# A change to a kernel

A Trainium2 kernel in raw Bass. Each change is traced through the code before it is run; then its result is given, and at the end why.

## The inputs

From the reference program:

~~~python
D_MODEL = 1024
BATCH = 1
SEQ = 256
DEPTH = 1
DEC_BATCH = 1
DEC_SEQ = 256
PAST_LEN = 128
N_MOD = 6
D_SGU = D_MODEL
CHUNK = 128
SGU_HEADS = D_SGU // 128
SGU_HEAD_DIM = D_SGU // SGU_HEADS
D_POOL = D_MODEL
POOL_WINDOWS = (2, 4, 8, 16)
POOL_GROUPS = len(POOL_WINDOWS)
POOL_GROUP_DIM = D_POOL // POOL_GROUPS
N_BRANCH = 2
D_IN = 2 * D_SGU + D_POOL + N_BRANCH * D_MODEL
N_GROUPS = 4
EXPERTS_PER_GROUP = 8
N_EXPERTS = N_GROUPS * EXPERTS_PER_GROUP
TOP_K = 2
D_EXPERT = D_MODEL // 2
EXPERT_BLOCK = 128
ALPHA = (2.0 * DEPTH) ** 0.25
BETA = (8.0 * DEPTH) ** -0.25
LN_EPS = 1e-5
kernel_name = "hybrid_sgu_pool_hmoe_encoder"
_drawn_inputs = setup_inputs
def setup_inputs(seed: int = 0) -> dict:
    key = jax.random.key(seed)
    ks = jax.random.split(key, 32)
    def nrm(k, shape, scale):
        return jax.random.normal(k, shape, jnp.float32) * scale
    L, D = DEPTH, D_MODEL
    return {
        "x_prompt": nrm(ks[0], (BATCH, SEQ, D), 1.0),
        "x_sample": nrm(ks[1], (DEC_BATCH, DEC_SEQ, D), 1.0),
        "c_prompt": nrm(ks[2], (BATCH, D), 1.0),
        "c_sample": nrm(ks[3], (DEC_BATCH, D), 1.0),
        "w_mod": nrm(ks[4], (L, D, N_MOD * D), 0.5 * D ** -0.5),
        "b_mod": nrm(ks[5], (L, N_MOD * D), 0.01),
        "w_in": nrm(ks[6], (L, D, D_IN), D ** -0.5),
        "b_in": nrm(ks[7], (L, D_IN), 0.01),
        "w_spatial": nrm(ks[8], (L, SGU_HEADS, CHUNK, CHUNK), CHUNK ** -0.5),
        "b_spatial": 1.0 + nrm(ks[9], (L, SGU_HEADS, CHUNK), 0.1),
        "sgu_g": 1.0 + nrm(ks[10], (L, D_SGU), 0.05),
        "sgu_b": nrm(ks[11], (L, D_SGU), 0.01),
        "w_pool": nrm(ks[12], (L, POOL_GROUPS, POOL_GROUP_DIM, POOL_GROUP_DIM), POOL_GROUP_DIM ** -0.5),
        "pool_scale": 1.0 + nrm(ks[13], (L, D_POOL), 0.05),
        "w_branch_a": nrm(ks[14], (L, D_SGU, D), D_SGU ** -0.5),
        "w_branch_b": nrm(ks[15], (L, D_POOL, D), D_POOL ** -0.5),
        "w_out": nrm(ks[16], (L, D, D), BETA * D ** -0.5),
        "ln1_g": 1.0 + nrm(ks[17], (L, D), 0.05),
        "ln1_b": nrm(ks[18], (L, D), 0.01),
        "w_router_group": nrm(ks[19], (L, D, N_GROUPS), D ** -0.5),
        "b_router_group": nrm(ks[20], (L, N_GROUPS), 0.01),
        "w_router_expert": nrm(ks[21], (L, D, N_EXPERTS), D ** -0.5),
        "b_router_expert": nrm(ks[22], (L, N_EXPERTS), 0.01),
        "w_exp_gate": nrm(ks[23], (L, N_EXPERTS, D, D_EXPERT), D ** -0.5),
        "w_exp_up": nrm(ks[24], (L, N_EXPERTS, D, D_EXPERT), D ** -0.5),
        "w_exp_down": nrm(ks[25], (L, N_EXPERTS, D_EXPERT, D), BETA * D_EXPERT ** -0.5),
        "ln2_g": 1.0 + nrm(ks[26], (L, D), 0.05),
        "ln2_b": nrm(ks[27], (L, D), 0.01),
    }
def setup_inputs(seed=0):
    import zlib
    import numpy as np
    out = dict(_drawn_inputs(seed))
    spreads = {}
    factors = {'b_mod': 8.0,
     'b_in': 8.0,
     'b_spatial': 8.0,
     'sgu_g': 22.994,
     'sgu_b': 64.0,
     'pool_scale': 8.0,
     'ln1_b': 5.219,
     'b_router_group': 57.491,
     'b_router_expert': 51.264,
     'ln2_b': 6.241}
    for name, (base, spread) in spreads.items():
        noise = np.random.default_rng([zlib.crc32(name.encode()), seed]).standard_normal(out[name].shape)
        drawn = base * np.exp(spread * noise) if base else spread * noise
        out[name] = __import__('jax').numpy.asarray(drawn.astype(out[name].dtype))
    for name, factor in factors.items():
        out[name] = (out[name] * factor).astype(out[name].dtype)
    return out
~~~

## The kernel

This version passes the check below. Parts that the changes do not touch are left out, as marked.

~~~python
import concourse.bass as bass
from concourse import mybir
from contextlib import ExitStack
D = 1024
REQ = 2
SEQ = 256
TOK = REQ * SEQ
KC = D // 128
TILES = TOK // 128
HALF = 64
D_IN = 5 * D
NEXP = 32
NGRP = 4
EPG = NEXP // NGRP
DE = D // 2
FC = DE // 128
CAP = 64
ASSIGN = 2 * TOK
FURTHER = ASSIGN // CAP
# ... lines 20 to 26 left out
SEG_V, SEG_P, SEG_GB, SEG_WB, SEG_U, SEG_GA, SEG_WA, SEG_WO = range(8)
# ... lines 28 to 31 left out
def hybrid_encoder(nc, x_prompt, x_sample, c_prompt, c_sample, w_mod, b_mod, w_in, b_in, w_spatial,
# ... lines 33 to 41 left out
    with ctx:
# ... lines 43 to 47 left out
        K = 1024
        SLOT = 48 * K
        R0 = 3 * SLOT
        S0 = R0 + 16 * K
        gate_w = [at(f"gate_w{s}", [128, KC, DE], f32, s * SLOT) for s in range(3)]
        up_w = [at(f"up_w{s}", [128, KC, DE], f32, s * SLOT + 16 * K) for s in range(3)]
# ... lines 54 to 111 left out
        n0 = at("n0", [128, NEXP], f32, P0 + 128)
# ... lines 113 to 129 left out
        h2 = [at(f"h2_{i}", [128, KC, 128], f32, T0 + o) for i, o in enumerate((12288, 16384, 20480, 8192))]
# ... lines 131 to 138 left out
        both = at("both", [128, TILES + 1, NEXP], bf16, Q0 + 1760)
# ... lines 140 to 149 left out
        x_t = at("x_t", [128, 5, 4, CAP], f32, T0 + 24576)
        x_rows = at("x_rows", [128, 512], f32, T0 + 29696)
        hid_t = at("hid_t", [128, FC, CAP], f32, T0 + 31744)
        sel = at("sel", [128, TILES, 2, CAP], f32r, T0 + 32768)
        slot_of = at("slot_of", [128, NEXP, TILES], f32, T0 + 34816)
        hid_t_x = at("hid_t_x", [128, FC, CAP], f32, T0 + 35840)
        sg_hid = at("sg_hid", [128, DE], f32, T0 + 36864)
        sel_x = at("sel_x", [128, TILES, 2, CAP], f32r, T0 + 36864)
# ... lines 158 to 161 left out
        B = [ctx.enter_context(nc.psum_tensor(f"bank{i}", [128, 512], f32)) for i in range(8)]
# ... lines 163 to 247 left out
        dve_h2lo = sem("dve_h2lo")
# ... lines 249 to 255 left out
        e_gu = [sem(f"e_gu{s}") for s in range(3)]
# ... lines 257 to 260 left out
        m_sem = {n: sem("e_" + n) for n in ("sl", "xs", "xr", "xtr", "xt", "gum", "silu", "hid", "htr", "ht", "ym", "yo")}
        x_sem = {n: sem("x_" + n) for n in ("sl", "xs", "xr", "xtr", "xt", "gum", "silu", "hid", "htr", "ht", "ym", "yo")}
# ... lines 263 to 267 left out
        dve_gx = sem("dve_gx")
# ... lines 269 to 287 left out
        def win_cols(seg, unit):
            first = {SEG_U: 0, SEG_V: D, SEG_P: 2 * D, SEG_GA: 3 * D, SEG_GB: 4 * D}[seg] + 512 * unit
# ... lines 290 to 304 left out
        def _(sp):
# ... lines 306 to 326 left out
            def load_gate_up(e, s):
                if isinstance(e, int) and e == NEXP - 1:
                    for chunks, loaded in ((slice(0, KC // 2), e_half), (slice(KC // 2, KC), e_gu[s])):
                        sp.dma_start(gate_w[s][:, chunks, :], gate_src(w_exp_gate, e)[:, chunks, :]).then_inc(loaded, 16)
                        sp.dma_start(up_w[s][:, chunks, :], gate_src(w_exp_up, e)[:, chunks, :]).then_inc(loaded, 16)
                    return
                sp.dma_start(gate_w[s][:, :, :], gate_src(w_exp_gate, e)).then_inc(e_gu[s], 16)
                sp.dma_start(up_w[s][:, :, :], gate_src(w_exp_up, e)).then_inc(e_gu[s], 16)
# ... lines 335 to 345 left out
            def next_gate_up(e, s):
# ... lines 347 to 349 left out
                sp.wait_ge(x_sem["gum"], done + 1)
                sp.sem_inc(sp_go, 1)
                load_gate_up(e, s)
            def next_down(e, d):
# ... lines 354 to 356 left out
                sp.wait_ge(x_sem["ym"], done + 1)
# ... lines 358 to 372 left out
            last = TILES - 1
            sp.dma_start(y_prompt[0, HALF * last:HALF * last + HALF, :], y_second[last][0:HALF, :]).then_inc(s_out, 16)
            sp.wait_ge(s_out, 32 * TILES)
        @block.gpsimd
        def _(pool):
# ... lines 378 to 403 left out
            for n in range(8):
# ... lines 405 to 420 left out
                for r in range(REQ):
                    edges.append((src[:, r, 8 - w // 2:8], C_EDGE + 16 * g, w // 2))
                    if w > 2:
                        first = 8 - w // 2 + SEQ - w // 2 + 1
# ... lines 425 to 462 left out
            def store(y, turn, done, rows):
                row = turn * CAP
                pool.dma_start(round_y[bass.ds(row, rows), 0:512], y[0:rows, :]).then_inc(done, 16)
                pool.dma_start(round_y[bass.ds(row, rows), 512:1024], y[64:64 + rows, :]).then_inc(done, 16)
            def turns_of(e):
                more = pool.value_load(tab[0:1, 0, bass.ds(e, 1)], min_val=0, max_val=7)
                first = pool.value_load(tab[0:1, 1, bass.ds(e, 1)], min_val=0, max_val=FURTHER)
                return more, first
            def further_rounds(e, more, first):
                def store_further(r):
                    turn = pool.snap(e + 1 + first + r)
                    pool.wait_ge(x_sem["yo"], first + r + 2)
                    pool.sem_inc(pool_go, 1)
                    store(yout_x, turn, x_st, CAP)
                with pool.If(more > 0):
                    with pool.Fori(0, more) as r:
                        store_further(r)
            def expert(e, s):
                more, first = turns_of(e)
                turn = pool.snap(first + e)
                pool.wait_ge(m_sem["yo"], e + 1)
# ... lines 484 to 510 left out
        def _(pe):
            def mm(out, lhsT, rhs, start=True, stop=True):
                return pe.matmul(out, lhsT, rhs, start=start, stop=stop, skip_group_check=True)
# ... lines 514 to 525 left out
            for i in range(TILES):
# ... lines 527 to 529 left out
                for kc in range(KC):
                    bank = B[2 * (i % 2) + kc // 4]
# ... lines 532 to 585 left out
            def pooled(g):
# ... lines 587 to 594 left out
                for o in range(2):
                    cols = slice(128 * o, 128 * o + 128)
# ... lines 597 to 628 left out
            for n in range(8):
# ... lines 630 to 633 left out
                for c in range(TILES):
                    x = mm(MX[n % 2][:, 128 * c:128 * c + 128], v_nat[:, c, 128 * n:128 * n + 128], ws_t[:, n, :])
# ... lines 636 to 646 left out
            def out_half(i, c):
                bank = B[2 * (i % 2) + c]
                tokens = slice(128 * i, 128 * i + 128)
                if i >= 2:
                    pe.wait_ge(dve_gated, 2 * (i - 2) + c + 1)
                for kc in range(KC):
# ... lines 653 to 659 left out
                    mm(bank[:, :], h_hi[:, kc, tokens], lo, start=(kc == 0), stop=False)
                    mm(bank[:, :], h_hi[:, kc, tokens], hi, start=False, stop=False)
                    x = mm(bank[:, :], h_lo[:, kc, tokens], hi, start=False, stop=(kc == KC - 1))
# ... lines 663 to 671 left out
            def h2_transposes(i, banks):
                if i < 2:
                    pe.wait_ge(act_h2, i + 1)
                    by_chunk = h2[i]
# ... lines 676 to 678 left out
                for hb in range(2):
                    for k in range(4):
                        x = pe.transpose(banks[hb][:, 128 * k:128 * k + 128], by_chunk[:, 4 * hb + k, :], ident)
                    x.then_inc(pe_rt, 1)
            def logits(i):
                for kc in range(KC):
                    if kc == 4 and i == TILES - 1:
                        pe.wait_ge(dve_h2t, 1)
                    elif kc % 4 == 0:
                        pe.wait_ge(act_rt, 2 * i + kc // 4 + 1)
                    x = mm(B[6][:, 64 * i:64 * i + NGRP + NEXP], h2_t[i % 2][:, kc, :], wr[:, kc, :], start=(kc == 0), stop=(kc == KC - 1))
                x.then_inc(pe_lg, 1)
            def keep_clock(n):
                for _ in range(n):
                    mm(B[7][:, :], ident, cst[:, 0:512])
            h2_transposes(0, (B[4], B[5]))
            pe.wait_ge(dve_gated, 6)
# ... lines 696 to 709 stand in the diff
                for c in range(2):
                    j = 2 + c
                    x = mm(bank[64 * c:64 * c + 64, :], cst[32 * j:32 * j + 2, C_SEL + 64 * r:C_SEL + 64 * r + 64], modrow[32 * j:32 * j + 2, 2, :])
            x.then_inc(pe_lg, 1)
            keep_clock(1)
            pe.wait_ge(dve_rt, 1)
            before, every, nothing, first_half = (before_m[:, j, :] for j in range(4))
            behind, ahead = request_m[:, 0, :], request_m[:, 1, :]
            def count(first, last, lhsT, src, start=False, stop=False):
                w = last - first + 1
                return mm(B[7][:, NEXP * first:NEXP * (last + 1)], lhsT,
# ... lines 721 to 723 left out
            for back in range(1, TILES):
                count(back, 3, behind, 1)
                count(0, 3 - back, ahead, 1 + back)
            for i in range(TILES):
                x = count(4, 4, every, 1 + i, stop=(i == TILES - 1))
            x.then_inc(pe_lg, 1)
# ... lines 730 to 740 stand in the diff
                    for piece in (h2_hi, h2_lo):
# ... lines 742 to 757 stand in the diff
                view = hd[CAP:128, :].rearrange("c (p f) -> c f p", f=FC)
                for fc in range(FC):
                    x = pe.transpose(bank[:, CAP * fc:CAP * fc + CAP], view[:, fc, :], ident[CAP:128, CAP:128])
                x.then_inc(sm["htr"], 1)
            def down(ht, d, bank, chunks):
                for fc in chunks:
                    mm(bank[0:CAP, :], ht[:, fc, :], down_w[d][:, fc, 0:512], start=(fc == 0), stop=(fc == FC - 1))
                    x = mm(bank[CAP:128, :], ht[:, fc, :], down_w[d][:, fc, 512:1024], start=(fc == 0), stop=(fc == FC - 1))
                return x
            def expert(e, last=False, turns=None):
                s, d, a = e % 3, e % 2, e % 2
                loaded = 32 * (e // 3 + 1)
                if last:
# ... lines 771 to 778 stand in the diff
                        x = pe.transpose(B[2][:, 128 * i:128 * i + 128], sel_last[:, i, :, :].rearrange("p a c -> p (a c)"), ident)
# ... lines 780 to 801 stand in the diff
                    pe.wait_ge(act_rt, 2 * TILES + 1)
                else:
# ... lines 804 to 826 stand in the diff
                    gate_up(x_t_x, s, B[4], x_sem)
                    pe.wait_ge(x_sem["hid"], turns + 1)
                    h_transposes(sg_hid, B[7], x_sem)
                    pe.wait_ge(x_sem["ht"], turns + 1)
# ... lines 831 to 837 stand in the diff
            def last_rows(i):
                for c in range(2):
                    rows = slice(CAP * c, CAP * c + CAP)
                    x = mm(sums[i][c][:, :], last_t[rows, i, :], yout[1][rows, :], start=False, stop=True)
# ... lines 842 to 850 stand in the diff
                expert(e)
            last_turns = turns_of(NEXP - 1)
            allx = pe.value_load(tab[0:1, 1, NEXP:NEXP + 1], min_val=0, max_val=FURTHER)
            expert(30)
            expert(31, last=True, turns=last_turns)
            pe.wait_ge(act_res, 1)
# ... lines 857 to 859 left out
            pe.wait_ge(m_sem["yo"], NEXP)
# ... lines 861 to 864 left out
            pe.wait_ge(x_sem["yo"], allx + 1)
            for i in (2, 3):
# ... lines 867 to 869 left out
                for j, y in enumerate((y_first, y_second)):
                    for c in range(2):
                        mm(sums[i][c][:, :], scaling[:, j, i - 2, :], y[i][:, 512 * c:512 * c + 512], start=False, stop=False)
                last_rows(i)
        @block.scalar
        def _(act):
            def copy(out, in_, scale=1.0):
                return act.activation(out, in_, ACT.Copy, scale=scale)
            def split_hi(b):
# ... lines 879 to 884 left out
                copy(w_hi[b % 2][:, :, :], raw[:, u % 2, :, 128 * (b % 4):128 * (b % 4) + 128]).then_inc(act_whi, 1)
# ... lines 886 to 895 left out
            for i in range(TILES):
                act.wait_ge(pe_xt, i + 1)
                for hb in range(2):
                    copy(n_t[:, 4 * hb:4 * hb + 4, 128 * i:128 * i + 128],
                         B[2 * (i % 2) + hb][:, :].rearrange("p (k n) -> p k n", k=4)).then_inc(act_nt, 1)
            split_hi(0)
            split_hi(1)
            for kc in H_ORDER:
# ... lines 904 to 908 left out
                elif kc in H_POOL:
                    act.wait_ge(pool_aff, H_POOL.index(kc) + 1)
                    x = copy(h_hi[:, kc, :], h32[:, kc, :])
                else:
                    act.wait_ge(dve_aff, H_VECTOR.index(kc) + 2)
                    x = copy(h_hi[:, kc, :], h32[:, kc, :])
# ... lines 915 to 928 left out
            def d_high(n):
# ... lines 930 to 932 left out
                copy(d_hi[:, n % 2, :], d32[n % 2][:, :]).then_inc(act_dhi, 1)
            def pool_w_high(g):
# ... lines 935 to 937 left out
                copy(wp_hi[:, :, :], wp_raw[:, g, :, :]).then_inc(act_wphi, 1)
            def pool_evac(g):
                for o in range(2):
# ... lines 941 to 946 left out
                    copy(a_hi[:, 2 * g + o, :], g32[o][:, :]).then_inc(act_phi, 1)
# ... lines 948 to 985 left out
            def a_high(n):
                act.wait_ge(dve_a, n + 1)
                copy(a_hi[:, n, :], d32[n % 2][:, :]).then_inc(act_ahi, 1)
# ... lines 989 to 1001 left out
            def wo_high(c, j):
                act.wait_ge(s_w[c], 16 * 8)
                copy(wo_hi[c][j][:, :, :], raw[:, c, 2 * j:2 * j + 2, :]).then_inc(act_wohi, 1)
            for n in range(8):
# ... lines 1006 to 1012 left out
                copy(h_hi[:, n, :].rearrange("p (i r q) -> p r i q", i=TILES, r=REQ),
                     d32[n % 2][:, :].rearrange("p (r i q) -> p r i q", i=TILES, r=REQ)).then_inc(act_mhi, 1)
                if n == 2:
                    act.wait_ge(s_xres, 32)
                    copy(res[:, :, :], res[:, :, :], scale=ALPHA).then_inc(act_alpha, 1)
# ... lines 1018 to 1026 left out
            def deviation2(i):
                act.wait_ge(dve_mean, 2 * i + 3)
                act.activation(squares1[:, :], res[:, i, :], ACT.Square, bias=rs[:, 2, i:i + 1], accum_out=rs[:, 3, i:i + 1]).then_inc(act_sq, 1)
                act.wait_ge(act_sq, 5 + 4 * i)
                act.activation(rs[:, 4, i:i + 1], rs[:, 3, i:i + 1], ACT.Sqrt, bias=eps_col[:, :], scale=1.0 / D).then_inc(act_sq, 1)
            def h2_columns(i, hb, banks):
                act.wait_ge(pe_rt, 2 * i + hb + 1)
                if i >= 2:
                    act.wait_ge(pe_lg, i - 1)
                copy(h2_t[i % 2][:, 4 * hb:4 * hb + 4, :], banks[hb][:, :].rearrange("p (k n) -> p k n", k=4)).then_inc(act_rt, 1)
            def chunk_order(i):
                act.wait_ge(dve_h2, i + 1)
                copy(h2[i][:, :, :], z_row[i % 2][:, :].rearrange("t (p k) -> t k p", k=KC)).then_inc(act_h2, 1)
            for i in range(TILES - 1):
                deviation1(i)
# ... lines 1042 to 1055 stand in the diff
            act.wait_ge(pe_lg, TILES + 1)
            copy(gate2_half[0][:, :], B[5][:, :])
            copy(gate2_half[1][:, :], B[1][:, :]).then_inc(act_rt, 1)
            act.wait_ge(dve_st, 3)
            act.activation(q1[:, 2:6, :].rearrange("p k i -> p (k i)"), q1[:, 6:10, :].rearrange("p k i -> p (k i)"), ACT.Exp).then_inc(act_rt, 1)
            act.wait_ge(dve_st, 4)
            act.activation(q1[:, 12, :], q1[:, 11, :], ACT.Exp).then_inc(act_rt, 1)
# ... lines 1063 to 1071 stand in the diff
                act.activation(sgb[0:CAP, :], bank[0:CAP, :], ACT.Silu).then_inc(sm["silu"], 1)
            def hid_columns(sm, bank, ht, n):
                act.wait_ge(sm["htr"], n + 1)
                copy(ht[:, :, :].rearrange("p f c -> p (f c)"), bank[:, 0:FC * CAP]).then_inc(sm["ht"], 1)
            act.sem_inc(x_sem["yo"], 1)
            def turns_of(e):
                more = act.value_load(tab[0:1, 0, bass.ds(e, 1)], min_val=0, max_val=7)
                first = act.value_load(tab[0:1, 1, bass.ds(e, 1)], min_val=0, max_val=FURTHER)
                return more, first
            def further_rounds(more, first):
                with act.If(more > 0):
                    with act.Fori(0, more) as r:
                        turns = act.snap(first + r)
                        act.wait_ge(x_sem["xs"], turns + 1)
                        copy(x_rows_x[0:CAP, :], B[6][0:CAP, :])
                        copy(x_rows_x[CAP:128, :], B[7][CAP:128, :]).then_inc(x_sem["xr"], 1)
                        gate_silu(x_sem, B[4], sg_hid, turns, 1)
                        hid_columns(x_sem, B[7], hid_t_x, turns)
            def expert(e, turns=None):
                if e == 0:
# ... lines 1092 to 1098 stand in the diff
                    act.wait_ge(pe_sel, 1)
                    copy(last_t[:, :, :].rearrange("p i n -> p (i n)"), B[2][:, :]).then_inc(act_sel, 1)
                hid_columns(m_sem, B[3], hid_t, e)
                if e == 0:
# ... lines 1103 to 1110 stand in the diff
            last_turns = turns_of(NEXP - 1)
            expert(30)
            expert(31, turns=last_turns)
            act.activation(fin[:, 4, 0:1], eps_col[:, :], ACT.Sqrt).then_inc(act_sq, 1)
            def second_scaled(i):
                act.wait_ge(f_g[i], 32)
                copy(y_second[i][:, :], y_second[i][:, :], scale=route_w[:, 1, i:i + 1]).then_inc(f_s, 1)
# ... lines 1118 to 1144 left out
            last = TILES - 1
            act.dma_start(y_sample[0, HALF * last:HALF * last + HALF, :], y_second[last][HALF:128, :]).then_inc(s_out, 16)
        @block.vector
        def _(dve):
# ... lines 1149 to 1153 left out
            def rstd(first, w):
                c = slice(first, first + w)
# ... lines 1156 to 1164 left out
            def stats(src, i):
                for hb in range(2):
                    ch.did(dve.bn_stats(st[:, i, hb, :], src[:, 512 * hb:512 * hb + 512]))
# ... lines 1168 to 1177 left out
            for i in range(TILES):
                dve.tensor_scalar(xin[:, i, :], xin[:, i, :], mv[:, i, 0:1], rs[:, 2, i:i + 1],
                                  ALU.subtract, ALU.mult).then_inc(dve_n, 1)
# ... lines 1181 to 1184 left out
            def split_lo(b):
# ... lines 1186 to 1188 left out
                dve.tensor_tensor(w_lo[par][:, :, :], raw[:, u % 2, :, 128 * (b % 4):128 * (b % 4) + 128],
                                  w_hi[par][:, :, :].bitcast(f32), ALU.subtract).then_inc(dve_wlo, 1)
# ... lines 1191 to 1205 left out
            def h_low(done, kc):
# ... lines 1207 to 1211 left out
                dve.tensor_tensor(h_lo[:, kc, :], h32[:, kc, :], h_hi[:, kc, :].bitcast(f32), ALU.subtract).then_inc(dve_hlo, 1)
# ... lines 1213 to 1231 left out
            def centred(n):
# ... lines 1233 to 1238 left out
                dve.scalar_tensor_tensor(out=d32[n % 2][:, :].rearrange("p (r s) -> p r s", r=REQ),
                                         in0=wsum[(g + 1) % 2][:, :, 8 - w // 2:8 - w // 2 + SEQ], scalar=1.0 / w,
                                         in1=zpad[n % 2][:, :, 8:8 + SEQ], op0=ALU.mult, op1=ALU.subtract).then_inc(dve_d, 1)
            def d_low(n):
                dve.wait_ge(act_dhi, n + 1)
                dve.tensor_tensor(d_lo[:, n % 2, :], d32[n % 2][:, :], d_hi[:, n % 2, :].bitcast(f32), ALU.subtract).then_inc(dve_dlo, 1)
            def pool_w_low(g):
                dve.wait_ge(act_wphi, g + 1)
                dve.tensor_tensor(wp_lo[:, :, :], wp_raw[:, g, :, :], wp_hi[:, :, :].bitcast(f32), ALU.subtract).then_inc(dve_wplo, 1)
            def pool_low(g):
                for o in range(2):
                    dve.wait_ge(act_phi, 2 * g + o + 1)
                    dve.tensor_tensor(a_lo[:, 2 * g + o, :], g32[o][:, :], a_hi[:, 2 * g + o, :].bitcast(f32),
                                      ALU.subtract).then_inc(dve_plo, 1)
# ... lines 1253 to 1273 left out
            for n in range(8):
# ... lines 1275 to 1284 left out
                if n == 3:
                    dve.wait_ge(dve_row, 2)
                    for j in range(2):
                        rows = modrow[32 * j:32 * j + 2, 2, :]
# ... lines 1289 to 1309 left out
            def a_low(n):
                dve.wait_ge(act_ahi, n + 1)
                dve.tensor_tensor(a_lo[:, n, :], d32[n % 2][:, :], a_hi[:, n, :].bitcast(f32), ALU.subtract).then_inc(dve_alo, 1)
# ... lines 1313 to 1330 left out
            def wo_low(c, j):
                dve.wait_ge(act_wohi, 4 * c + j + 1)
                dve.tensor_tensor(wo_lo[c][:, 2 * j:2 * j + 2, :], raw[:, c, 2 * j:2 * j + 2, :],
                                  wo_hi[c][j][:, :, :].bitcast(f32), ALU.subtract).then_inc(dve_wolo, 1)
            def by_tile(row):
                return row.rearrange("p (i r q) -> p r i q", i=TILES, r=REQ)
            for n in range(8):
# ... lines 1338 to 1353 left out
                dve.tensor_tensor(by_tile(h_lo[:, n, :]), d32[n % 2][:, :].rearrange("p (r i q) -> p r i q", i=TILES, r=REQ),
                                  by_tile(h_hi[:, n, :]).bitcast(f32), ALU.subtract).then_inc(dve_mlo, 1)
# ... lines 1356 to 1427 left out
            link(dve.tensor_tensor(lg[:, :, :], B[6][:, 0:256].rearrange("p (i n) -> p i n", i=TILES)[:, :, 0:NL],
                                   br_bc[:, :].rearrange("p (a n) -> p a n", a=1).broadcast_to([128, TILES, NL]), ALU.add))
            def iota(w):
                return cst[:, C_IOTA:C_IOTA + w].rearrange("p (a n) -> p a n", a=1).broadcast_to([128, TILES, w])
            def col(k, w):
                return q1[:, k, :].rearrange("p (i a) -> p i a", a=1).broadcast_to([128, TILES, w])
# ... lines 1434 to 1442 left out
            dve.tensor_tensor(q1[:, 6:10, :].rearrange("p g i -> p i g"), lgg, col(0, NGRP), ALU.subtract).then_inc(dve_st, 1)
            link(dve.tensor_tensor(seltmp[:, :, :, :], lg[:, :, NGRP:].rearrange("p i (g e) -> p i g e", g=NGRP),
                                   oh_g.rearrange("p i (g a) -> p i g a", a=1).broadcast_to([128, TILES, NGRP, EPG]), ALU.mult))
# ... lines 1446 to 1449 left out
            def by_group(oh):
                return oh[:, :, :].rearrange("p i (a e) -> p i a e", a=1).broadcast_to([128, TILES, NGRP, EPG])
            group = oh_g.rearrange("p i (g a) -> p i g a", a=1).broadcast_to([128, TILES, NGRP, EPG])
            link(dve.tensor_tensor(q[3][:, :, :], q[4][:, :, :], q[6][:, :, :], ALU.add))
            dve.tensor_tensor(both[:, 1:, :].rearrange("p i (g e) -> p i g e", g=NGRP), group, by_group(q[3]), ALU.mult).then_inc(dve_rt, 1)
            dve.tensor_tensor(q1[:, 11, :], q1[:, 13, :], q1[:, 10, :], ALU.subtract).then_inc(dve_st, 1)
            for j, oh in enumerate((q[4], q[6])):
# ... lines 1457 to 1460 left out
            def slots_by_tile(w):
                return slots[:, :].rearrange("p (a n) -> p a n", a=1).broadcast_to([128, w, CAP])
            def chosen_pair(out, columns):
                return dve.tensor_tensor(out[:, :, :, :],
                                         slots[:, :].rearrange("p (i a s) -> p i a s", i=1, a=1).broadcast_to([128, TILES, 2, CAP]),
                                         columns.rearrange("p a (i s) -> p i a s", s=1).broadcast_to([128, TILES, 2, CAP]), ALU.is_equal)
            def chosen_rows(out, column):
                return dve.tensor_tensor(out, slots_by_tile(TILES),
                                         slot_of[:, column, :].rearrange("p (i a) -> p i a", a=1).broadcast_to([128, TILES, CAP]), ALU.is_equal)
            link(dve.scalar_tensor_tensor(out=slot_of[:, :, :], in0=B[7][:, 0:NEXP * TILES].rearrange("p (i n) -> p n i", i=TILES), scalar=1.0,
                                          in1=both[:, 1:, :].rearrange("p i n -> p n i"), op0=ALU.add, op1=ALU.mult))
            for a in range(2):
                chosen_rows(sel[:, :, a, :], a).then_inc(m_sem["sl"], 1)
            def positions(first_rows, out):
                link(dve.tensor_tensor(place[:, :, :], B[7][:, 0:NEXP * TILES].rearrange("p (i n) -> p i n", i=TILES),
                                       first_rows.rearrange("p (a n) -> p a n", a=1).broadcast_to([128, TILES, NEXP]), ALU.add))
                link(dve.tensor_tensor(prod[:, :, :, :], onehot[:, :, :, :],
                                       place[:, :, :].rearrange("p (a i) n -> p a i n", a=1).broadcast_to([128, 2, TILES, NEXP]), ALU.mult))
# ... lines 1479 to 1491 left out
            link(dve.tensor_scalar(further, cnt, float(CAP), None, ALU.is_gt))
            for k in range(2, TOK // CAP):
                link(dve.scalar_tensor_tensor(out=further, in0=cnt, scalar=float(CAP * k), in1=further, op0=ALU.is_gt, op1=ALU.add))
            link(dve.tensor_copy(tab[0:1, 0, 0:NEXP], further[0:1, :]))
            link(dve.tensor_tensor_scan(upto, ones[:, 0:NEXP], further, 0.0, ALU.mult, ALU.add))
            link(dve.tensor_tensor(earlier, upto, further, ALU.subtract))
# ... lines 1498 to 1501 left out
            link(dve.tensor_scalar(earlier, earlier, float(CAP), None, ALU.mult))
            dve.wait_ge(pe_lg, TILES + 3)
            ch.did(dve.tensor_scalar(n0[:, :], B[6][:, 256:256 + NEXP], slot_p[:, 0:1], None, ALU.subtract))
            positions(earlier, pos_y).then_inc(dve_rt, 1)
            def columns_in(xt, bank):
                return dve.tensor_copy(xt, bank[:, :].rearrange("p (k c s) -> p c k s", k=4, c=2))
            def gate_of_slots(out, first_sem, count, of_first, of_second):
                dve.wait_ge(first_sem, count)
                dve.tensor_scalar(out[:, :], gate2_half[1][:, :], of_second, None, ALU.mult).then_inc(first_sem, 1)
                dve.wait_ge(first_sem, count + 1)
                dve.scalar_tensor_tensor(out=out[:, :], in0=gate2_half[0][:, :], scalar=of_first, in1=out[:, :],
                                         op0=ALU.mult, op1=ALU.add).then_inc(first_sem, 1)
                dve.wait_ge(first_sem, count + 2)
            def turns_of(e):
# ... lines 1516 to 1531 stand in the diff
                        gate_of_slots(yout_x, dve_gx, 6 * turns + 4, side[:, 0, 3:4], side[:, 1, 3:4])
                        dve.wait_ge(x_sem["xtr"], turns + 1)
                        columns_in(x_t_x[:, :, :, :], B[6]).then_inc(x_sem["xt"], 1)
                        dve.wait_ge(x_sem["silu"], turns + 1)
                        dve.tensor_tensor(sg_hid[CAP:128, :], B[4][CAP:128, :], sg_hid[0:CAP, :], ALU.mult).then_inc(x_sem["hid"], 1)
                        dve.wait_ge(x_sem["ym"], turns + 2)
                        dve.tensor_tensor(yout_x[:, :], B[5][:, :], yout_x[:, :], ALU.mult).then_inc(x_sem["yo"], 1)
            def first_chunks(count):
                dve.wait_ge(m_sem["xtr"], count)
                columns_in(x_t[:, 0:5:4, :, :], B[2]).then_inc(m_sem["xt"], 1)
            def last_chunks(count, bank):
                dve.wait_ge(m_sem["xt"], count - 1)
                dve.tensor_copy(x_t[:, 2, :, :], x_t[:, 4, :, :])
                dve.wait_ge(m_sem["xtr"], count)
                columns_in(x_t[:, 1:4:2, :, :], bank).then_inc(m_sem["xt"], 1)
            def next_pair(first):
                if first < NEXP:
                    chosen_pair(sel, slot_of[:, first:first + 2, :]).then_inc(m_sem["sl"], 1)
            def expert(e, turns=None):
# ... lines 1551 to 1557 left out
                else:
                    dve.wait_ge(m_sem["yo"], e)
                if s == 0:
                    w = min(3, NEXP - e)
                    dve.tensor_scalar(side[:, 0, 0:w], n0[:, e:e + w], -0.5, None, ALU.is_gt).then_inc(dve_g, 1)
                    dve.tensor_scalar(side[:, 1, 0:w], n0[:, e:e + w], -0.5, None, ALU.is_le).then_inc(dve_g, 1)
# ... lines 1564 to 1588 stand in the diff
            expert(30)
            chosen_rows(is_last[:, :, :], NEXP - 1).then_inc(dve_sel, 1)
            dve.wait_ge(dve_sel, 1)
            dve.tensor_tensor(sel_last[:, :, :, :], is_last[:, :, :].rearrange("p i (a c) -> p i a c", a=1).broadcast_to([128, TILES, 2, CAP]),
                              w_last[:, :].rearrange("p (i a c) -> p i a c", a=1, c=1).broadcast_to([128, TILES, 2, CAP]), ALU.mult).then_inc(dve_sel, 1)
            for j in range(2):
# ... lines 1595 to 1646 left out
            expert(31, turns=last_turns)
# ... lines 1648 to 1700 left out
~~~

## The check

Each version is built for the chip and then run in the instruction-level simulator with its race detector on. The run must end, and the outputs must be finite and agree with the reference within bounds. A version can fail by a data race, a semaphore race, a deadlock, NaN or inf, wrong values, a read of memory that it has not written, or a refusal by the build. The simulator fills memory that was never written with NaN and refuses most reads of bytes that still belong to an earlier tile.

## Change 1, to the kernel above

~~~diff
--- before.py
+++ after.py
@@ -696,14 +696,12 @@
             h2_transposes(1, (B[0], B[1]))
             pe.wait_ge(dve_gated, 8)
             h2_transposes(2, (B[2], B[3]))
-            keep_clock(1)
             logits(0)
             keep_clock(1)
             logits(1)
-            keep_clock(1)
+            logits(2)
             pe.wait_ge(act_rt, 2)
             h2_transposes(3, (B[4], B[5]))
-            logits(2)
             logits(3)
             keep_clock(2)
             for r, bank in enumerate((B[5], B[1])):
@@ -730,11 +728,12 @@
             for i in range(TILES):
                 x = mm(B[6][:, 256:256 + NEXP], first_half, both[:, 1 + i, :], start=(i == 0), stop=(i == TILES - 1))
             x.then_inc(pe_lg, 1)
-            def selected_alone(a, bank):
+            def selected_alone(a, bank, chunks):
+                cols = slice(128 * chunks.start, 128 * chunks.stop)
                 for i in range(TILES):
                     for c in range(2):
-                        x = mm(bank[CAP * c:CAP * c + CAP, :], sel[:, i, a, :].bitcast(f32), h2[i][:, 4 * c:4 * c + 4, :].rearrange("p k n -> p (k n)"),
-                               start=(i == 0), stop=(i == TILES - 1))
+                        piece = h2[i][:, 4 * c + chunks.start:4 * c + chunks.stop, :].rearrange("p k n -> p (k n)")
+                        x = mm(bank[CAP * c:CAP * c + CAP, cols], sel[:, i, a, :].bitcast(f32), piece, start=(i == 0), stop=(i == TILES - 1))
                 return x
             def selected(chosen, bank, c):
                 for i in range(TILES):
@@ -742,16 +741,16 @@
                         x = mm(bank[:, :], chosen[:, i, :, :].rearrange("p a s -> p (a s)"), piece[i][:, 4 * c:4 * c + 4, :].rearrange("p k n -> p (k n)"),
                                start=(i == 0 and piece is h2_hi), stop=(i == TILES - 1 and piece is h2_lo))
                 return x
-            def x_transposes(rows, bank):
-                for k in range(4):
+            def x_transposes(rows, bank, chunks=range(4)):
+                for k in chunks:
                     x = pe.transpose(bank[:, 128 * k:128 * k + 128], rows[:, 128 * k:128 * k + 128], ident)
                 return x
-            def gate_up(xt, s, bank, sm, halves=None):
-                for kc in range(KC):
-                    if halves is not None and kc == KC // 2:
+            def gate_up(xt, s, bank, sm, halves=None, order=range(KC)):
+                for n, kc in enumerate(order):
+                    if halves is not None and n == KC // 2:
                         pe.wait_ge(*halves)
-                    mm(bank[0:CAP, :], xt[:, kc // 4, kc % 4, :], gate_w[s][:, kc, :], start=(kc == 0), stop=(kc == KC - 1))
-                    x = mm(bank[CAP:128, :], xt[:, kc // 4, kc % 4, :], up_w[s][:, kc, :], start=(kc == 0), stop=(kc == KC - 1))
+                    mm(bank[0:CAP, :], xt[:, kc // 4, kc % 4, :], gate_w[s][:, kc, :], start=(n == 0), stop=(n == KC - 1))
+                    x = mm(bank[CAP:128, :], xt[:, kc // 4, kc % 4, :], up_w[s][:, kc, :], start=(n == 0), stop=(n == KC - 1))
                 x.then_inc(sm["gum"], 1)
             def h_transposes(hd, bank, sm):
                 pe.sem_inc(pe_go, 1)
@@ -771,8 +770,13 @@
                     pe.wait_ge(e_half, 32)
                 else:
                     pe.wait_ge(e_gu[s], loaded)
-                pe.wait_ge(m_sem["xt"], e + 1 if e < 2 else e - a + 2)
-                gate_up(x_t[:, 2 * a:2 * a + 2, :, :], s, B[0], m_sem, halves=(e_gu[s], loaded) if last else None)
+                if e == 0:
+                    pe.wait_ge(m_sem["xt"], 1)
+                    gate_up(x_t[:, 0:2, :, :], s, B[0], m_sem, halves=(m_sem["xt"], 2), order=(0, 1, 4, 5, 2, 3, 6, 7))
+                else:
+                    pe.wait_ge(m_sem["xt"], 3 if e == 1 else e - a + 3)
+                    gate_up(x_t[:, 2 * a:2 * a + 2, :, :], s, B[0], m_sem, halves=(e_gu[s], loaded) if last else None)
+                    more, first = turns or turns_of(e)
                 if last:
                     pe.wait_ge(dve_sel, 6)
                     for i in range(TILES):
@@ -780,22 +784,25 @@
                     x.then_inc(pe_sel, 1)
                 if e == 0:
                     pe.wait_ge(m_sem["sl"], 2)
-                    selected_alone(1, B[2]).then_inc(m_sem["xs"], 1)
+                    selected_alone(1, B[2], slice(0, 4)).then_inc(m_sem["xs"], 1)
                 elif e == 1:
                     pe.wait_ge(dve_h2lo, TILES)
                     pe.wait_ge(m_sem["sl"], 3)
                     selected(sel, B[2], 0).then_inc(m_sem["xs"], 1)
-                    selected(sel, B[6], 1).then_inc(m_sem["xs"], 1)
+                    selected(sel, B[5], 1).then_inc(m_sem["xs"], 1)
                 elif e < NEXP - 2:
-                    pe.wait_ge(m_sem["xt"], e + 2)
+                    pe.wait_ge(m_sem["xt"], e + 3)
                     if a == 0:
                         pe.wait_ge(m_sem["sl"], e // 2 + 3)
                     selected(sel, B[2], a).then_inc(m_sem["xs"], 1)
                 pe.wait_ge(m_sem["hid"], e + 1)
                 h_transposes(sg_hid, B[3], m_sem)
                 if e < NEXP - 2:
-                    pe.wait_ge(m_sem["xr"], e + 2 if e < 2 else e + 3)
+                    pe.wait_ge(m_sem["xr"], e + 3 if e < 2 else e + 4)
                     x_transposes(x_rows, B[2]).then_inc(m_sem["xtr"], 1)
+                if e:
+                    with pe.If(more > 0):
+                        further_selected(first)
                 pe.wait_ge(m_sem["ht"], e + 1)
                 pe.wait_ge(e_dn[d], 16 * (e // 2 + 1))
                 if e == 0:
@@ -804,23 +811,31 @@
                     pe.wait_ge(m_sem["yo"], e)
                 down(hid_t, d, B[1], range(FC // 2))
                 if e == 1:
-                    pe.wait_ge(m_sem["xr"], 4)
-                    x_transposes(x_rows, B[6]).then_inc(m_sem["xtr"], 1)
+                    pe.wait_ge(m_sem["xr"], 5)
+                    x_transposes(x_rows, B[5]).then_inc(m_sem["xtr"], 1)
                 down(hid_t, d, B[1], range(FC // 2, FC)).then_inc(m_sem["ym"], 1)
                 if e == 0:
                     pe.wait_ge(dve_rt, 2)
-                further_rounds(e, s, d, *(turns or turns_of(e)))
+                    more, first = turns_of(e)
+                further_rounds(e, s, d, more, first)
             def turns_of(e):
                 more = pe.value_load(tab[0:1, 0, bass.ds(e, 1)], min_val=0, max_val=7)
                 first = pe.value_load(tab[0:1, 1, bass.ds(e, 1)], min_val=0, max_val=16)
                 return more, first
+            def further_selected(turns):
+                pe.wait_ge(dve_h2lo, TILES)
+                pe.wait_ge(x_sem["sl"], turns + 1)
+                selected(sel_x, B[6], 0)
+                selected(sel_x, B[7], 1).then_inc(x_sem["xs"], 1)
             def further_rounds(e, s, d, more, first):
-                def further_round(turns):
+                def further_round(r):
+                    turns = pe.snap(first + r)
                     pe.wait_ge(x_sem["yo"], turns + 1)
-                    pe.wait_ge(dve_h2lo, TILES)
-                    pe.wait_ge(x_sem["sl"], turns + 1)
-                    selected(sel_x, B[6], 0)
-                    selected(sel_x, B[7], 1).then_inc(x_sem["xs"], 1)
+                    if e:
+                        with pe.If(r > 0):
+                            further_selected(turns)
+                    else:
+                        further_selected(turns)
                     pe.wait_ge(x_sem["xr"], turns + 1)
                     x_transposes(x_rows_x, B[6]).then_inc(x_sem["xtr"], 1)
                     pe.wait_ge(x_sem["xt"], turns + 1)
@@ -831,7 +846,7 @@
                     down(hid_t_x, d, B[5], range(FC)).then_inc(x_sem["ym"], 1)
                 with pe.If(more > 0):
                     with pe.Fori(0, more) as r:
-                        further_round(pe.snap(first + r))
+                        further_round(r)
             sums = ((B[6], B[7]), (B[2], B[4]), (B[0], B[3]), (B[1], B[5]))
             def residual(i, c):
                 mm(sums[i][c][:, :], ident, res[:, i, 512 * c:512 * c + 512], start=True, stop=False)
@@ -842,9 +857,11 @@
                 x.then_inc(f_z, 1)
             pe.wait_ge(act_h2, TILES)
             pe.wait_ge(m_sem["sl"], 1)
-            selected_alone(0, B[2]).then_inc(m_sem["xs"], 1)
-            pe.wait_ge(m_sem["xr"], 1)
-            x_transposes(x_rows, B[2]).then_inc(m_sem["xtr"], 1)
+            for h in range(2):
+                selected_alone(0, B[2 + h], slice(2 * h, 2 * h + 2)).then_inc(m_sem["xs"], 1)
+            for h in range(2):
+                pe.wait_ge(m_sem["xr"], h + 1)
+                x_transposes(x_rows, B[4 - 2 * h], range(2 * h, 2 * h + 2)).then_inc(m_sem["xtr"], 1)
             pe.sem_inc(x_sem["ym"], 1)
             pe.sem_inc(x_sem["gum"], 1)
             for e in range(NEXP - 2):
@@ -1042,14 +1059,14 @@
                 if i:
                     chunk_order(i - 1)
                 deviation2(i)
+            for hb in range(2):
+                h2_columns(0, hb, (B[4], B[5]))
             deviation1(3)
             for hb in range(2):
-                h2_columns(0, hb, (B[4], B[5]))
-            for hb in range(2):
                 h2_columns(1, hb, (B[0], B[1]))
-            deviation2(3)
             for hb in range(2):
                 h2_columns(2, hb, (B[2], B[3]))
+            deviation2(3)
             chunk_order(2)
             h2_columns(3, 0, (B[4], B[5]))
             chunk_order(3)
@@ -1063,9 +1080,13 @@
             def rows_in(count, bank):
                 act.wait_ge(m_sem["xs"], count)
                 copy(x_rows[:, :], bank[:, :]).then_inc(m_sem["xr"], 1)
-            rows_in(1, B[2])
-            act.wait_ge(m_sem["xtr"], 1)
-            copy(x_t[:, 0:2, :, :], B[2][:, :].rearrange("p (k c s) -> p c k s", k=4, c=2)).then_inc(m_sem["xt"], 1)
+            for h in range(2):
+                act.wait_ge(m_sem["xs"], h + 1)
+                copy(x_rows[:, 256 * h:256 * h + 256], B[2 + h][:, 256 * h:256 * h + 256]).then_inc(m_sem["xr"], 1)
+            for h in range(2):
+                act.wait_ge(m_sem["xtr"], h + 1)
+                copy(x_t[:, 0:2, 2 * h:2 * h + 2, :],
+                     B[4 - 2 * h][:, 256 * h:256 * h + 256].rearrange("p (k c s) -> p c k s", k=2, c=2)).then_inc(m_sem["xt"], 1)
             copy(res[:, :, :], res[:, :, :], scale=ALPHA).then_inc(act_res, 1)
             def gate_silu(sm, bank, sgb, n, ones):
                 act.wait_ge(sm["gum"], n + ones + 1)
@@ -1092,7 +1113,7 @@
                     act.wait_ge(dve_rt, 2)
                 gate_silu(m_sem, B[0], sg_hid, e, 0)
                 if e < NEXP - 2:
-                    rows_in(e + 2 if e < 2 else e + 3, B[2])
+                    rows_in(e + 3 if e < 2 else e + 4, B[2])
                 if turns is not None:
                     for j, row in enumerate((ln2_g, ln2_b)):
                         act.dma_start(ln2_bc[:, j, :], row[0, :].partition_broadcast(128)).then_inc(s_ln2, 16)
@@ -1103,8 +1124,8 @@
                     for i in range(TILES):
                         copy(h2_hi[i][:, :, :], h2[i][:, :, :]).then_inc(act_h2hi, 1)
                 if e == 1:
-                    act.wait_ge(m_sem["xtr"], 3)
-                    rows_in(4, B[6])
+                    act.wait_ge(m_sem["xtr"], 4)
+                    rows_in(5, B[5])
                 further_rounds(*(turns or turns_of(e)))
             for e in range(NEXP - 2):
                 expert(e)
@@ -1516,16 +1537,22 @@
                 more = dve.value_load(tab[0:1, 0, bass.ds(e, 1)], min_val=0, max_val=7)
                 first = dve.value_load(tab[0:1, 1, bass.ds(e, 1)], min_val=0, max_val=16)
                 return more, first
+            def further_chosen(e, turns):
+                column = slot_of[:, e, :]
+                dve.tensor_scalar(column, column, float(CAP), None, ALU.subtract).then_inc(dve_gx, 1)
+                dve.tensor_scalar(n0[:, e:e + 1], n0[:, e:e + 1], float(CAP), None, ALU.subtract).then_inc(dve_gx, 1)
+                dve.wait_ge(x_sem["yo"], turns + 1)
+                dve.wait_ge(dve_gx, 6 * turns + 2)
+                chosen_pair(sel_x, column.rearrange("p (a i) -> p a i", a=1).broadcast_to([128, 2, TILES])).then_inc(x_sem["sl"], 1)
             def further_rounds(k, more, first):
                 with dve.If(more > 0):
                     with dve.Fori(0, more) as r:
                         turns = dve.snap(first + r)
-                        column = slot_of[:, k, :]
-                        dve.tensor_scalar(column, column, float(CAP), None, ALU.subtract).then_inc(dve_gx, 1)
-                        dve.tensor_scalar(n0[:, k:k + 1], n0[:, k:k + 1], float(CAP), None, ALU.subtract).then_inc(dve_gx, 1)
-                        dve.wait_ge(x_sem["yo"], turns + 1)
-                        dve.wait_ge(dve_gx, 6 * turns + 2)
-                        chosen_pair(sel_x, column.rearrange("p (a i) -> p a i", a=1).broadcast_to([128, 2, TILES])).then_inc(x_sem["sl"], 1)
+                        if k:
+                            with dve.If(r > 0):
+                                further_chosen(k, turns)
+                        else:
+                            further_chosen(k, turns)
                         dve.tensor_scalar(side[:, 0, 3:4], n0[:, k:k + 1], -0.5, None, ALU.is_gt).then_inc(dve_gx, 1)
                         dve.tensor_scalar(side[:, 1, 3:4], n0[:, k:k + 1], -0.5, None, ALU.is_le).then_inc(dve_gx, 1)
                         dve.wait_ge(x_st, 32 * turns + 16)
@@ -1564,25 +1591,32 @@
                 if e >= 3:
                     dve.wait_ge(y_st[s], 32 * (e // 3))
                 gate_of_slots(yout[s], dve_g, 2 * (e // 3 + 1) + 2 * e, side[:, 0, s:s + 1], side[:, 1, s:s + 1])
+                if e:
+                    more, first = turns or turns_of(e)
+                    with dve.If(more > 0):
+                        dve.wait_ge(m_sem["htr"], e + 1)
+                        further_chosen(e, first)
                 if e == 0:
-                    dve.wait_ge(m_sem["xtr"], 2)
+                    dve.wait_ge(m_sem["xtr"], 3)
                     columns_in(x_t[:, 2:4, :, :], B[2]).then_inc(m_sem["xt"], 1)
                     next_pair(2)
                     for i in range(TILES):
                         dve.wait_ge(act_h2hi, i + 1)
                         dve.tensor_tensor(h2_lo[i][:, :, :], h2[i][:, :, :], h2_hi[i][:, :, :].bitcast(f32), ALU.subtract).then_inc(dve_h2lo, 1)
                 elif e == 1:
-                    first_chunks(3)
-                    last_chunks(4, B[6])
+                    first_chunks(4)
+                    last_chunks(5, B[5])
                     next_pair(4)
                 elif e < NEXP - 2 and e % 2 == 0:
-                    first_chunks(e + 3)
+                    first_chunks(e + 4)
                 elif e < NEXP - 2:
-                    last_chunks(e + 3, B[2])
+                    last_chunks(e + 4, B[2])
                     next_pair(e + 3)
                 dve.wait_ge(m_sem["ym"], e + 1)
                 dve.tensor_tensor(yout[s][:, :], B[1][:, :], yout[s][:, :], ALU.mult).then_inc(m_sem["yo"], 1)
-                further_rounds(e, *(turns or turns_of(e)))
+                if e == 0:
+                    more, first = turns_of(e)
+                further_rounds(e, more, first)
             for e in range(NEXP - 2):
                 expert(e)
             last_turns = turns_of(NEXP - 1)
~~~

### Trace

1. Hunks in order.
- PE 696: two `keep_clock` calls go; `logits(2)` moves ahead of `h2_transposes(3, ...)`. Touches `act_rt`, `pe_lg`, B[4] to B[7].
- PE 730: `selected_alone` takes a chunk slice.
- PE 742: `x_transposes` takes chunks; `gate_up` takes an order.
- PE 771: expert 0 waits for `xt` 1 then 2; other `xt` waits gain 1; `turns_of` moves earlier.
- PE 780: expert 1's second bank goes B[6] to B[5]; `xt`, `xr` waits gain 1; new early `further_selected` (B[6], B[7], `sel_x`).
- PE 804, 831: B[5], `xr` 5; `further_selected` is split out and skipped at r = 0 for e > 0.
- PE 842: prologue in halves, selections into B[2], B[3], transposes into B[4], B[2].
- ACT 1042: `h2_columns(0)` moves before `deviation1(3)`; `deviation2(3)` after `h2_columns(2)`.
- ACT 1063: half copies into `x_rows`, `x_t`.
- ACT 1092, 1103: `xs`, `xtr` counts gain 1; B[5].
- DVE 1516: `further_chosen` is split out (`slot_of`, `n0`, `sel_x`, `dve_gx`).
- DVE 1564: early `further_chosen` behind `htr`; `xtr` counts gain 1; B[5].

2. Can `logits(2)` before `h2_transposes(3)` form a cycle? It waits for `act_rt` 5 and 6, from `h2_columns(2, ·)`. Those need `pe_rt` 5, 6 (from `h2_transposes(2)`, already issued) and `pe_lg` 1 (`logits(0)`, earlier). `h2_transposes(3)` needs tile 3's vector work after `deviation2(3)`, which ACT now issues right after `h2_columns(2)`, so the new PE order fits the new ACT order. `h2_columns(0)` needs `pe_rt` 2, fed by `chunk_order(0)` in the loop above it. `h2_transposes(2)` follows `pe.wait_ge(dve_gated, 8)`; the vector lines for `dve_gated` are left out. `deviation1(3)` still precedes `h2_columns(1)`, `act_sq` keeps its order, and `act_rt` still counts 1 to 6 in tile order. No cycle shows in the printed lines.

3. Prologue banks. h = 0: B[2] columns 0:256, pieces `h2[i][:, 0:2]` and `[4:6]`, `xs` = 1. h = 1: B[3] columns 256:512, `xs` = 2. ACT copies them to `x_rows` 0:256 and 256:512, `xr` 1 and 2. Transposes k = 0, 1 go to B[4] after `xr` 1; k = 2, 3 go to B[2] columns 256:512 after `xr` 2, which follows ACT's read of B[2] on ACT's queue. The two groups per bank write partitions 0:64 and 64:128; the Trainium skill (PSUM — Partial Sum Buffer) states that groups in different quadrants of a bank are independent. B[3] was last read by `h2_columns(2, 1)`, covered by `act_rt` 6 in `logits(2)`. B[4] was read by `h2_columns(3, 0)`; it and the `dve_h2t` copy are both awaited in `logits(3)`. ACT's first `x_t` copy fills k = 0, 1 for c = 0, 1, that is kc 0, 1, 4, 5; the order `(0, 1, 4, 5, 2, 3, 6, 7)` waits `xt` 2 at n = 4. The layouts agree. `selected_alone(1, B[2], ...)` comes after that wait, so ACT has left B[2].

4. Main counts. `xs`: prologue 2, e = 0 gives 3, e = 1 gives 4 and 5, then e + 4 (6 at e = 2, 33 at e = 29). `rows_in` waits 3, 4, 5, then e + 4. `xr` and `xtr` rise identically; PE waits `xr` 3, 4, 5, e + 4; DVE waits `xtr` 3, 4, 5, e + 4. `xt`: ACT 1, 2; DVE 3 at e = 0; 4, 5 at e = 1; e + 4 after. `gate_up` waits 3 (e = 1), 5 (e = 2, 3), 33 (e = 30, 31); 33 is given at e = 29. `last_chunks(5)` waits `xt` 4, its own `first_chunks`. All match.

5. B[5] at e = 1. Earlier readers: ACT's `gate2_half[0]` copy, covered by `act_rt` ≥ 9 at e = 0, and a further round of expert 0, where DVE multiplies from B[5] and increments `x_sem["yo"]`. On DVE that multiply precedes `next_pair`-independent work of expert 1, including the `hid` increment, but PE's `selected(sel, B[5], 1)` comes before `pe.wait_ge(m_sem["hid"], 2)`. Its waits on DVE are `xt` 3, `dve_h2lo` 4 and `sl` 3, all incremented in DVE's expert 0 before `further_rounds`. So if expert 0 has a further round, PE goes from `down(hid_t_x, d, B[5], ...)` through `gate_up` to a write of B[5] with no wait on `x_sem["yo"]`. `gate_up` at e = 1 has no such wait in the printed lines either. This is unordered, but only when expert 0 holds more than 64 tokens; 1024 assignments over 32 experts average 32, skewed by router biases of spread near 0.5.

6. Early `sel_x` write. `sel_x` and `sg_hid` both start at `T0 + 36864`, 2048 bytes each (4·2·64·4 and 512·4), so they alias fully. DVE's early `further_chosen` waits `m_sem["htr"]` e + 1, so PE's transposes have read `sg_hid`. PE then waits `x_sem["sl"]` and reads `sel_x`. The next writer of these bytes is the round's `gate_silu(x_sem, ...)`, after `x_sem["xs"]` on ACT. That ordering holds.

7. Cycle through the new `htr` wait? DVE waits `htr` e + 1 before `first_chunks`. `htr` needs `hid` e + 1, which DVE must give earlier; that line lies in 1551 to 1557, left out, and no printed line after the new wait gives it, so it stands above. PE's `x_transposes` needs `xr` from ACT only. `further_selected` needs `x_sem["sl"]`, which needs `x_sem["yo"]` first + 1, given by DVE's own earlier rounds or ACT's seed. At e = 1 `dve_h2lo` is complete. No cycle.

8. Early writes of B[6], B[7]. They follow `x_sem["sl"]` turns + 1, which follows `yo` turns + 1, so the previous round's readers are finished. At e = 1 B[6] is no longer used by the main path. `positions` reads B[7] and `n0` reads B[6] before `dve_rt` 2, awaited by PE at e = 0. From expert 0 on, ACT reads them only in its `further_rounds`, after `xs`. Closed by `x_sem["sl"]`.

9. Early subtraction from `n0` and `slot_of`. `side[:, :, 0:w]` reads `n0[:, e:e + w]` at s = 0; the subtraction comes after `gate_of_slots`, whose wait on `dve_g` covers those reads. `slot_of[:, e]` was read by `next_pair` at least one expert earlier; for e = 1 in the prologue, and `htr` follows PE's wait on `sl`. For e = 31: `chosen_rows(is_last, NEXP - 1)` runs before `expert(31)`, and `dve_sel` is awaited. `dve_gx` keeps six increments per turn in the same order, since `further_chosen` gives 6·turns + 1 and + 2 before the `side` pair.

10. `turns_of(e)` for e ≥ 1 reads `tab` after each engine's e = 0 load, so it is written. `e` is a Python integer in these loops, so `if e:` resolves at build.

11. Weighing. Counts, layouts and aliases close. The one open fault is step 5: PE's write of B[5] at e = 1 against DVE's read of B[5] in expert 0's further round, present only if expert 0 overflows 64 slots, which these inputs make possible but less likely than not. Otherwise the riskiest new access is the early `sel_x` write over `sg_hid`, closed by `dve.wait_ge(m_sem["htr"], e + 1)`. The forecast is a pass, with a data race as the alternative.

Verdict before the run: it passes the check (chance of passing: 64 in 100).

### Result

The version passed the check.

## Why change 1 passed

A near version failed with a data race:

~~~text
PsumBankConflict: PSUM bank conflict (core 0): Activation READ(bank2) and the earlier PE WRITE(bank2) both use PSUM bank 2, partitions 0-31, and nothing orders them: the earlier instruction is PE instruction #1892 and engine Activation is only synchronized with PE instructions through #1885.
Prior Instruction I-6407 :  PE Matmult out=[dt.float32@bank2_set+256:[[512, 64], [1, 256]]] in=[dt.float32@h2_3_161_set+256:[[1024, 128], [1, 256]], dt.float32@sel_192_set+384:[[512, 128], [1, 64]]] start_tensor_calc=False stop_tensor_calc=True tile_size=(128, 64) tile_position=(0, 0) 
[cut]
~~~

From that version to this one:

~~~diff
--- before.py
+++ after.py
@@ -859,8 +859,8 @@
             pe.wait_ge(m_sem["sl"], 1)
             for h in range(2):
-                selected_alone(0, B[2], slice(2 * h, 2 * h + 2)).then_inc(m_sem["xs"], 1)
+                selected_alone(0, B[2 + h], slice(2 * h, 2 * h + 2)).then_inc(m_sem["xs"], 1)
             for h in range(2):
                 pe.wait_ge(m_sem["xr"], h + 1)
-                x_transposes(x_rows, B[2], range(2 * h, 2 * h + 2)).then_inc(m_sem["xtr"], 1)
+                x_transposes(x_rows, B[4 - 2 * h], range(2 * h, 2 * h + 2)).then_inc(m_sem["xtr"], 1)
             pe.sem_inc(x_sem["ym"], 1)
             pe.sem_inc(x_sem["gum"], 1)
@@ -1083,9 +1083,9 @@
             for h in range(2):
                 act.wait_ge(m_sem["xs"], h + 1)
-                copy(x_rows[:, 256 * h:256 * h + 256], B[2][:, 256 * h:256 * h + 256]).then_inc(m_sem["xr"], 1)
+                copy(x_rows[:, 256 * h:256 * h + 256], B[2 + h][:, 256 * h:256 * h + 256]).then_inc(m_sem["xr"], 1)
             for h in range(2):
                 act.wait_ge(m_sem["xtr"], h + 1)
                 copy(x_t[:, 0:2, 2 * h:2 * h + 2, :],
-                     B[2][:, 256 * h:256 * h + 256].rearrange("p (k c s) -> p c k s", k=2, c=2)).then_inc(m_sem["xt"], 1)
+                     B[4 - 2 * h][:, 256 * h:256 * h + 256].rearrange("p (k c s) -> p c k s", k=2, c=2)).then_inc(m_sem["xt"], 1)
             copy(res[:, :, :], res[:, :, :], scale=ALPHA).then_inc(act_res, 1)
             def gate_silu(sm, bank, sgb, n, ones):
~~~

The prologue was the fragile place. Split in halves, PE writes the second half while ACT copies the first. The rule comes from the Trainium skill (PSUM — Partial Sum Buffer): two engines on one bank × quadrant collide even at disjoint columns, so the guard goes by bank, not address.

`selected_alone(0, B[2 + h], ...)` puts half 1 in B[3] while ACT, after `xs` 1, reads B[2]. `x_transposes(x_rows, B[4 - 2 * h], ...)` puts transposes 0, 1 in B[4], and 2, 3 in B[2] only after `xr` 2, which follows ACT's read of B[2].

The near version kept both halves in B[2]. The message names PE #1892: a matmul to `bank2_set+256`, 64 partitions × 256 columns, from `h2_3` at +256 and `sel` at +384 (i = 3, a = 0), with stop set. That is h = 1, i = 3, c = 0. Eight matmuls per half put the end of h = 0, which raises `xs` 1, at #1885, where ACT's knowledge ends. The reader's line is cut from the message, but the only ACT read of B[2] between the waits on `xs` 1 and `xs` 2 is the copy of columns 0:256. The columns are disjoint, yet the bank and partitions 0-31 are shared; message and skill page agree. On a chip this would raise `PSUM_COLLISION` if the accesses overlap (not run).

The trace in hindsight. The forecast was right. Step 3 decided it: B[2], B[3], then B[4], and B[2] after `xr` 2, though it never stated that disjoint columns of one bank collide. The fault of step 5 stands in the passing version: `selected(sel, B[5], 1)` has no printed wait on `x_sem["yo"]` after expert 0's further round. The pass suggests, likely, that expert 0 held at most 64 tokens; no run of the overflow case is shown. Steps 2, 3 (`dve_h2t`) and 7 (`hid`) rested on left-out lines, and step 11 on a guess about routing. The run settles the cycle doubts of steps 2 and 7 only for branches these inputs take.

To carry over. When a PE-write, ACT-copy stage is split into pipelined halves, check that the half being written and the half being read lie in different PSUM banks or quadrants, since disjoint columns do not separate them. Each return to a bank and quadrant that another engine has read must be ordered after its last reader, for example by a wait that covers it.
